# A change to a kernel

A Trainium2 kernel in Tile. Each change is traced through the code before it is run; then its result is given, and at the end why.

## The inputs

From the reference program:

~~~python
D_MODEL = 1024
BATCH = 1
SEQ = 512
DEPTH = 2
PLE_DIM = 256
HEAD_DIM = 64
SB_WIDTH = D_MODEL // 4
SB_HEADS = SB_WIDTH // HEAD_DIM
MLA_WIDTH = D_MODEL // 2
MLA_HEADS = MLA_WIDTH // HEAD_DIM
MLA_NOPE_DIM = 64
MLA_ROPE_DIM = 32
MLA_V_DIM = HEAD_DIM
MLA_Q_RANK = 384
MLA_KV_RANK = 256
CONV_WIDTH = D_MODEL // 4
CONV_K = 3
MIX_WIDTH = SB_WIDTH + MLA_WIDTH + CONV_WIDTH
IN_SIZES = (SB_WIDTH, SB_WIDTH, SB_WIDTH,
            MLA_Q_RANK, MLA_KV_RANK, MLA_ROPE_DIM,
            CONV_WIDTH, CONV_WIDTH, CONV_WIDTH)
IN_WIDTH = sum(IN_SIZES)
D_FF = 2816
Q_BLOCK = 128
ROPE_BASE = 10000.0
EPS = 1e-6
NEG_INF = -1e30
N_HEADS_A = 12
N_KV_A = 4
IDX_HEADS = 8
IDX_DIM = 64
IDX_ROPE_DIM = 32
TOPK_MAX = 256
DIL_PATTERNS = ((128, 1), (512, 4), (2048, 16))
HEADS_PER_DIL = 4
N_MEM_HEADS = 4
MEM_TOKENS = 256
D_FF_2 = ((8 * D_MODEL // 3 + 255) // 256) * 256
BLK = 128
ROPE_THETA = 10000.0
NEG = -1e30
A_IN = sum(A_SIZES)
B_IN = sum(B_SIZES)
def setup_inputs(seed=0):
    out = dict(first_inputs(seed))
    for name, value in second_inputs(seed + 1).items():
        if name != "x":
            out[name + "_2"] = value
    return out
def setup_inputs(seed=0):
    import zlib
    import numpy as np
    out = dict(_drawn_inputs(seed))
    spreads = {}
    factors = {'g_mla_q': 6.565,
     'g_mla_kv': 4.512,
     'g_ple_pre': 3.488,
     'l0_norm_mix_2': 7.922,
     'l0_norm_mem_2': 8.0,
     'l0_norm_ffn_2': 7.766,
     'l1_norm_mix_2': 8.0,
     'l1_norm_mem_2': 22.373,
     'l1_norm_ffn_2': 21.551}
    for name, (base, spread) in spreads.items():
        noise = np.random.default_rng([zlib.crc32(name.encode()), seed]).standard_normal(out[name].shape)
        drawn = base * np.exp(spread * noise) if base else spread * noise
        out[name] = __import__('jax').numpy.asarray(drawn.astype(out[name].dtype))
    for name, factor in factors.items():
        out[name] = (out[name] * factor).astype(out[name].dtype)
    return out
~~~

## The kernel

This version passes the check below. Parts that the changes do not touch are left out, as marked.

~~~python
from contextlib import ExitStack, nullcontext
import concourse.bass as bass
import concourse.tile as tile
from concourse import mybir
import concourse._compat as _compat
def _quiet(msg, *args, **kwargs):
    pass
_compat.warn_once_per_call_stack = _quiet
_compat.log.warn_once_per_call_stack = _quiet
try:
    bass.log.warn_once_per_call_stack = _quiet
except Exception:
    pass
# ... lines 14 to 17 left out
AF = mybir.ActivationFunctionType
ALU = mybir.AluOpType
AX = mybir.AxisListType
PS = bass.MemoryType.PSUM
NEG = -1e30
# ... lines 23 to 30 stand in the diff
SEL_W = 363
STARTED = (12, 13, 2, 0, 6)
HALF_A = (0, 256)
HALF_B = (256, 512)
GAINS1 = ["g_ffn1_pre", "g_ffn1_post", "g_mix_pre", "g_mix_post",
          "g_ffn2_pre", "g_ffn2_post", "g_ple_pre", "g_ple_post"]
GAINS2 = ["l0_norm_mix_2", "l0_norm_mem_2", "l0_norm_ffn_2",
          "l1_norm_mix_2", "l1_norm_mem_2", "l1_norm_ffn_2", "final_norm_2"]
def gain_columns():
# ... lines 40 to 47 left out
        n += 2
        cols["w_conv", i] = n
        n += 6
    for g in GAINS2:
        cols[g, 0] = n
# ... lines 53 to 82 stand in the diff
    def consume(self, m, p, r):
        net = self.net
        c0, c1 = r
        x = net.x[m][:, c0:c1]
        net.V.tensor_tensor(x, p[:, :c1 - c0], x, op=ALU.add)
        net.square_into(self.accs, m, x, r, m >= 6)
        net.S.activation(x, x, AF.Copy, scale=net.g("final_norm_2", 0, m))
    def stats(self, r):
        self.rc[r] = self.net.rstd_cols(self.accs, r, 1024, "at")
    def update(self, r):
        net = self.net
        c0, c1 = r
        net.spread(self.R, r, self.rc[r], "at")
        for k in range(8):
            x = net.x[k][:, c0:c1]
            (net.G if k % 3 == 2 else net.V).tensor_tensor(x, x, self.R[:, c0:c1], op=ALU.mult)
            if k % 2:
                net.nc.sync.dma_start(
                    net.t["out"][(k - 1) * 128:(k + 1) * 128, c0:c1].rearrange("(u p) t -> p u t", p=128),
                    net.x2[k // 2].rearrange("p (u t) -> p u t", u=2)[:, :, c0:c1])
class Net:
    def __init__(self, tc, t):
        self.tc, self.nc, self.t = tc, tc.nc, t
        nc = tc.nc
        self.T, self.S, self.V, self.G = nc.tensor, nc.scalar, nc.vector, nc.gpsimd
        self.n = 0
        self.stage = "s"
        self.tab = None
        self.gcol, _ = gain_columns()
    def nm(self, s):
        self.n += 1
        return f"{self.stage}_{s}_{self.n}"
    def tl(self, role, dt=F32):
        pool, tag, bufs = self.roles[role]
        return pool.tile([128, 512], dt, tag=tag, name=self.nm(tag), bufs=bufs)
    def two(self, role):
# ... lines 119 to 124 stand in the diff
            self.turn += 1
        return self.pp.tile([128, 512], F32, tag=tag, name=self.nm(tag), bufs=BANKS[tag])
    def set_mode(self, attention):
        self.cycle, self.turn = ATT_CYCLE if attention else FFN_CYCLE, 0
    def small(self, w=4):
        return self.pc.tile([128, w], F32, tag=f"sm{w}", bufs=48, name=self.nm("sm"))
    def g(self, name, i, k):
        c = self.gcol[name, i] + k
        return self.gt[:, c:c + 1]
    def split(self, h, l, src, scale=None, eng=None):
        if scale is None:
            self.S.copy(h, src)
            return (eng or self.V).tensor_tensor(l, src, h.bitcast(F32), op=ALU.subtract)
        else:
            self.S.activation(h, src, AF.Copy, scale=scale)
            self.V.scalar_tensor_tensor(l, src, scale, h.bitcast(F32), op0=ALU.mult, op1=ALU.subtract)
    def weights(self, src, nb, width=128):
        per = 512 // width
        res = []
        for b0 in range(0, nb, per):
            m = min(per, nb - b0)
            n = m * width
            raw = self.pw.tile([128, 512], F32, tag="raw", bufs=N_RAW, name=self.nm("raw"))
            self.nc.sync.dma_start(raw[:, :n].rearrange("p (b w) -> p b w", w=width), src[:, b0:b0 + m])
            h = self.pw.tile([128, 512], F32R, tag="wh", bufs=N_W, name=self.nm("wh"))
            l = self.pw.tile([128, 512], F32R, tag="wl", bufs=N_W, name=self.nm("wl"))
            self.S.copy(h[:, :n], raw[:, :n])
            self.w_eng.tensor_tensor(l[:, :n], raw[:, :n], h[:, :n].bitcast(F32), op=ALU.subtract)
            res += [(h[:, b * width:(b + 1) * width], l[:, b * width:(b + 1) * width]) for b in range(m)]
        return res
    def fm(self, name, m):
        a = self.t[name]
        return self.weights(a[m], a.shape[2])
    def mm3(self, out, wh, wl, xh, xl, start, stop):
        T = self.T
        T.matmul(out, wh, xh, start=start, stop=False)
        T.matmul(out, wh, xl, start=False, stop=False)
        T.matmul(out, wl, xh, start=False, stop=stop)
    def gemm_tile(self, out, w, X, r=FULL, off=0):
        n = len(X)
# ... lines 165 to 185 stand in the diff
            self.V.tensor_tensor(out[rows, :], p[rows, :], by[rows, :], op=ALU.mult)
        else:
            self.V.scalar_tensor_tensor(out[rows, :], p[rows, :], factor, by[rows, :], op0=ALU.mult, op1=ALU.mult)
    def gemm_tok(self, out, w, X, ts):
        n = len(X)
        T = self.T
# ... lines 192 to 197 left out
    def square_into(self, accs, j, src, r=FULL, fast=False):
        c0, c1 = r
        n = len(accs)
        acc = accs[j % n][:, c0:c1]
        if j < n:
            self.S.activation(acc, src, AF.Square)
        else:
            sq = self.tl("sq")[:, c0:c1]
            self.S.activation(sq, src, AF.Square)
            (self.V if fast or (n > 1 and j % 2) else self.G).tensor_tensor(acc, acc, sq, op=ALU.add)
    def rstd(self, accs, R, r, dim, tag, post=1.0):
        c0, c1 = r
        nb = (c1 - c0) // 128
        rc = self.rstd_cols(accs, r, dim, tag, post)
        self.spread(R, r, rc, tag)
        return rc
    def rstd_cols(self, accs, r, dim, tag, post=1.0):
        c0, c1 = r
        nb = (c1 - c0) // 128
        acc = accs[0]
        for other in accs[1:]:
            self.V.tensor_tensor(acc[:, c0:c1], acc[:, c0:c1], other[:, c0:c1], op=ALU.add)
        p = self.ps(tag)
        for b in range(nb):
            self.T.matmul(p[:, b:b + 1], acc[:, c0 + b * 128:c0 + (b + 1) * 128], self.ones[:, 0:1],
                          start=True, stop=True)
        return self.rsqrt(p[:, :nb], dim, post)
# ... lines 225 to 255 stand in the diff
        return R, cols
    def setup(self, tmp):
        nc, V, G, pc = self.nc, self.V, self.G, self.pc
        from concourse.masks import make_identity
        self.ident = pc.tile([128, 128], F32, name="ident")
# ... lines 261 to 267 left out
        _, ng = gain_columns()
# ... lines 269 to 275 left out
        G.affine_select(m2, m, pattern=[[-1, 128]], compare_op=ALU.is_ge, fill=-NEG, base=0, channel_multiplier=1)
# ... lines 277 to 279 left out
        G.affine_select(m3, m, pattern=[[-1, 128]], compare_op=ALU.is_gt, fill=NEG, base=0, channel_multiplier=1)
# ... lines 281 to 284 left out
        for a in (64, 96):
            V.tensor_tensor(self.dupr[:, a:a + 32], self.ident[:, 64:96], self.ident[:, 96:128], op=ALU.add)
# ... lines 287 to 289 left out
    def tables(self, role):
        V = self.V
        self.tab = {}
        pos = {}
        for name, src, c in (("latent", "positions", 0), ("index_cos", "positions_2", 5),
                             ("index_sin", "positions_2", 10), ("cos", "positions_2", 15),
                             ("sin", "positions_2", 20)):
            if src not in pos:
                pi = self.tl(role, I32)
                self.nc.scalar.dma_start(pi, self.t[src].to_broadcast([128, 512]))
                pos = {src: self.tl(role)}
                V.tensor_copy(pos[src], pi)
            col = lambda j: self.cst[:, c + j:c + j + 1]
            ang, n = self.tl(role), self.tl(role)
            V.tensor_scalar(ang, pos[src], col(0), None, op0=ALU.mult)
            big = 12582912.0
            V.tensor_scalar(n, ang, 0.15915494309189535, col(1), op0=ALU.mult, op1=ALU.add)
            V.tensor_scalar(n, n, big, big, op0=ALU.add, op1=ALU.subtract)
# ... lines 308 to 310 left out
            for cc in (c1, c2, c3):
                V.scalar_tensor_tensor(ang, n, -cc, ang, op0=ALU.mult, op1=ALU.add)
            V.tensor_scalar(ang, ang, col(2), 3.1415925, op0=ALU.add, op1=ALU.min)
            V.tensor_scalar(ang, ang, -3.1415925, None, op0=ALU.max)
            self.S.activation(ang, ang, AF.Sin)
            V.tensor_scalar(ang, ang, col(3), col(4), op0=ALU.mult, op1=ALU.add)
            self.tab[name] = self.tc.dram_tile([128, 512], F32, name=self.nm("tab"))
            self.nc.scalar.dma_start(self.tab[name], ang)
    def load_table(self, name, role):
        t = self.tl(role)
        self.nc.scalar.dma_start(t, self.tab[name])
        return t
    def ffn_up(self, X, started, wname, R, hid):
        V, S, G = self.V, self.S, self.G
        def finish(f, pg, pu):
            t = self.tl("m")
            V.tensor_tensor(t, pg, R, op=ALU.mult)
            S.activation(t, t, AF.Silu)
            G.tensor_tensor(t, t, R, op=ALU.mult)
            a = self.tl("m")
            V.tensor_tensor(a, pu, t, op=ALU.mult)
            return self.split(hid[f][0], hid[f][1], a)
        def proj(c):
            if c < len(started):
                return started[c]
            w = self.fm(wname, c)
            p = self.ps("mm")
            self.gemm_tile(p, w, X)
            return p
        for f in range(22):
            if f == 4 and self.tab is None:
                with self.tc.issue_after(last.ins):
# ... lines 343 to 383 stand in the diff
            self.V.tensor_tensor(self.x[m][:, c0:c1], p[:, :c1 - c0], self.x[m][:, c0:c1], op=ALU.add)
            self.split_x(X, gname, i, r, m)
        return consume
    def pair(self, role):
        t = self.tl(role, F32R)
        return t[:, 0:256], t[:, 256:512]
    def softmax_pair(self, n, ps, norm):
        V, S = self.V, self.S
        low, den, out = self.small(), self.small(), []
        for s, p in enumerate(ps):
            V.tensor_reduce(low[:, s:s + 1], p[:, :n], axis=AX.X, op=ALU.min)
            P = self.tl("m")
            S.activation(P[:, :n], p[:, :n], AF.Exp, bias=low[:, s:s + 1], scale=-1.0, accum_out=den[:, s:s + 1])
            out.append(P)
        V.reciprocal(den[:, 0:2], den[:, 0:2])
        for s, P in enumerate(out):
            if norm is S:
                S.activation(P[:, :n], P[:, :n], AF.Copy, scale=den[:, s:s + 1])
# ... lines 402 to 404 left out
    def score_pair(self, outs, q, k, qs, ks, rows, mask=None, first=True, last=True):
        T = self.T
        for qi, ki, start, stop in ((0, 0, first, False), (0, 1, False, False), (1, 0, False, last)):
            if qi == 1 and mask is not None:
                for o in outs:
                    T.matmul(o[:, mask[0]], self.identb, mask[1], start=False, stop=False)
            for o, qq, kk, (r0, r1) in zip(outs, q, k, rows):
                T.matmul(o, qq[qi][r0:r1, qs], kk[ki][r0:r1, ks], start=start, stop=stop)
    def pair_out(self, Ps, V, c, Y, hf, causal):
        S, T = self.S, self.T
# ... lines 415 to 417 left out
        for j in range(nj):
            q0 = 128 if causal and j == nj - 1 else 0
            t = self.ps("tr")
# ... lines 421 to 425 left out
            S.copy(halves(h, q0), halves(t, q0))
            self.V.tensor_tensor(halves(l, q0), halves(t, q0), halves(h, q0).bitcast(F32), op=ALU.subtract)
            pts.append((halves(h, q0), halves(l, q0), q0))
        out = self.ps("out")
        for j, (h, l, q0) in enumerate(pts):
            self.mm3(halves(out, q0), V[j][0][:, c:c + 128], V[j][1][:, c:c + 128], h, l, j == 0, j == nj - 1)
        for s in range(2):
            rows = slice(64 * s, 64 * s + 64)
            h, l = (y[rows, hf * 256:hf * 256 + 256] for y in Y)
            src = out[rows, s * 256:s * 256 + 256]
            S.copy(h, src)
            self.V.tensor_tensor(l, src, h.bitcast(F32), op=ALU.subtract)
    def causal_out(self, weights, V, c, Y, halves=(0, 1)):
        for hf in halves:
            self.pair_out([weights(i) for i in (2 * hf, 2 * hf + 1)], V, c, Y, hf, True)
    def causal_pair(self, q, k, rows, V, c, Y, masks=None, halves=(0, 1)):
        def weights(i):
            n = (i + 1) * 128
            outs = [self.ps(("mm", "at")[i % 2]) for _ in range(2)]
            mask = (slice(i * 128, n), self.maskq) if masks is None else (slice(0, n), masks[i])
            self.score_pair([o[:, :n] for o in outs], q, k, slice(i * 128, n), slice(0, n), rows, mask)
            return self.softmax_pair(n, outs, self.norm_eng(i))
        self.causal_out(weights, V, c, Y, halves)
    def norm_eng(self, i):
        return self.G if i < 3 else self.S
    def mem_kv(self, name, gname):
        accs = [self.tl("m"), self.tl("m")]
        X = []
        for k in range(8):
# ... lines 455 to 457 left out
            acc = accs[k % 2][:, 0:256]
            if k < 2:
                self.S.activation(acc, m, AF.Square)
            else:
                self.S.activation(sq, m, AF.Square)
                (self.V if k % 2 else self.G).tensor_tensor(acc, acc, sq, op=ALU.add)
            h, l = self.pair("memx")
            self.split(h, l, m, self.g(gname, 0, k))
            X.append((h, l))
        R = self.tl("m")
        rc = self.rstd(accs, R, (0, 256), 1024, "at")
        K = []
        for m in range(2):
            p = self.ps("mm")
            self.gemm_tile(p[:, :256], self.fm(name + "_k", m), X, (0, 256))
# ... lines 473 to 477 left out
        return K, self.tok_values("mem", name + "_v", X, [rc[:, 0:1], rc[:, 1:2]], 2)
    def mem_pair(self, q, K, V, m, Y):
        for hf in range(2):
            Ps = []
            for i in (2 * hf, 2 * hf + 1):
                outs = [self.ps("at") for _ in range(2)]
# ... lines 484 to 486 left out
            self.pair_out(Ps, V, m * 128, Y, hf, False)
    def tok_values(self, role, name, X, cols, n_tok, first=0, step=1):
        a = self.t[name]
        w = [b for c in range(2) for b in self.weights(a[first + c], 4, 256)]
        res = []
        for tok in range(n_tok):
            ts = slice(tok * 128, (tok + 1) * 128) if step == 1 else slice(tok, 512, step)
            p = self.ps("mm")
            self.gemm_tok(p[:, :256], w, X, ts)
            h, l = self.pair(role if isinstance(role, str) else role[tok])
# ... lines 497 to 499 left out
    def mix1(self, i, X, started):
        V, S, G, T = self.V, self.S, self.G, self.T
        w = f"w_in{i}"
        R, rcol = self.pre_stats("at")
        self.w_eng = G
        while len(started) < M_START:
            p = self.ps("mm")
            self.gemm_tile(p, self.fm(w, len(started)), X)
            started.append(p)
        self.set_mode(True)
        def proj(m):
            if m < len(started):
                return started[m]
            p = self.ps("mm")
            self.gemm_tile(p, self.fm(w, m), X)
            return p
        Y = [None] * 8
        qk = []
        for m in range(4):
# ... lines 519 to 522 left out
            self.split(h, l, t, None, G)
# ... lines 524 to 526 left out
        def latent(m0, n, gname):
            cs, accs = [], [self.tl("m"), self.tl("m")]
# ... lines 529 to 547 left out
        V.tensor_tensor(t, p, R, op=ALU.mult)
        V.tensor_tensor(t, t, tab, op=ALU.mult)
# ... lines 550 to 556 left out
        for m in range(2):
            Y[m] = self.two("y")
            q, k = qk[m], qk[2 + m]
            def weights(i):
                n = (i + 1) * 128
                zs = [self.ps("at") for _ in range(2)]
                self.score_pair([z[:, :n] for z in zs], (q, q), (k, k), slice(i * 128, n), slice(0, n),
                                ((0, 64), (64, 128)), (slice(i * 128, n), self.maskt))
                ws = []
                for z in zs:
                    w, c = self.tl("m"), self.tl("m")
                    S.activation(c[:, :n], z[:, :n], AF.Sigmoid, scale=-1.0)
                    S.activation(w[:, :n], z[:, :n], AF.Sigmoid)
                    rev = c[:, :n][:, ::-1]
                    V.tensor_tensor_scan(rev, rev, self.ones.to_broadcast([128, n]), 1.0, op0=ALU.mult, op1=ALU.mult)
                    V.tensor_tensor(w[:, :n - 1], w[:, :n - 1], c[:, 1:n], op=ALU.mult)
                    ws.append(w)
                return ws
# ... lines 575 to 596 left out
            p = self.ps("mm")
# ... lines 598 to 606 left out
                pk[0] = self.ps("mm")
# ... lines 608 to 615 left out
            pq = self.ps("mm")
# ... lines 617 to 630 left out
    def rope_tile(self, p, RC, RS, role, order=None, scale=None):
# ... lines 632 to 635 left out
        self.G.tensor_tensor(a, s, a, op=ALU.add)
# ... lines 637 to 651 left out
        self.G.tensor_tensor(C, C, R, op=ALU.mult)
        self.G.tensor_tensor(Sn, Sn, R, op=ALU.mult)
# ... lines 654 to 660 left out
    def mix2a(self, X, started):
        V, S, G, T = self.V, self.S, self.G, self.T
        R, rcol = self.pre_stats("at")
        self.w_eng = G
        while len(started) < L_START:
            p = self.ps("mm")
            self.gemm_tile(p, self.fm("l0_w_in", len(started)), X)
# ... lines 668 to 673 left out
            p = self.ps("mm")
            self.gemm_tile(p, self.fm("l0_w_in", m), X)
# ... lines 676 to 680 left out
        self.mul_from(a, p, R, rows=slice(64, 128))
# ... lines 682 to 705 left out
                outs = [self.ps("at") for _ in range(2)]
# ... lines 707 to 734 left out
        Y = [None] * 8
# ... lines 736 to 762 left out
    def mix2b(self, X):
        V, S, G, T = self.V, self.S, self.G, self.T
        R, rcol = self.pre_stats("at")
# ... lines 766 to 768 left out
            started[m] = self.ps("mm")
# ... lines 770 to 790 left out
            p = self.ps("mm")
            self.gemm_tile(p, self.fm("l1_w_in", m), X)
            return p
        Y = [None] * 4
        for m in range(2):
            Y[2 + m] = self.two("y")
            qm = self.mem_queries(proj(12 + m), R)
            self.mem_pair(qm, mem[0], mem[1], m, Y[2 + m])
        RC, RS = self.rope_tables("cos", "sin", R)
        heads = []
        for m in range(2):
            k3, qg = [], []
            for g in range(3):
                order = None if g == 0 else 4
                k3.append(self.rope_tile(proj(4 * g + 2 + m), RC, RS, "k", order))
                qg.append(self.rope_tile(proj(4 * g + m), RC, RS, "q", order, -0.125))
# ... lines 807 to 809 left out
        for m in range(2):
            Y[m] = self.two("q")
            self.dilated_out(heads[m], vs, m, Y[m])
        return Y
    def stat(self, w):
        return self.pa.tile([128, w], F32, tag=f"st{w}", bufs=4, name=self.nm("st"))
    def dilated_weights(self, qg, k3, sel, mask):
        V, S, T = self.V, self.S, self.T
        rows = ((0, 64), (64, 128))
        st = self.stat(64)
        v = st.rearrange("p (l q x c) -> p l q x c", l=2, q=2, x=2)
        P = [[], []]
        for i in range(4):
            n = slice(i * 128, (i + 1) * 128)
            outs = [self.ps("at") for _ in range(2)]
# ... lines 825 to 831 left out
            for s, o in enumerate(outs):
                c = 4 * s + i
                p = self.tl("p")
                if i:
                    V.tensor_reduce(st[:, c:c + 41:40], o.rearrange("p (x k) -> p x k", x=2), axis=AX.X, op=ALU.min)
# ... lines 837 to 839 left out
                for x, (c0, c1) in enumerate(((a0, 256), (256, 512))):
                    S.activation(p[:, c0:c1], o[:, c0:c1], AF.Exp, bias=v[:, x, 0, x, c:c + 1], scale=-1.0,
# ... lines 842 to 844 left out
        q = self.ps("at")
# ... lines 846 to 857 left out
        low, w, f = self.stat(16), self.stat(32), self.stat(32)
        lv = low.rearrange("p (l c) -> p l c", l=2)
        wv, fv = (t.rearrange("p (l x c) -> p l x c", l=2, x=2) for t in (w, f))
        V.tensor_tensor(lv, v[:, :, 0, 0, :], v[:, :, 0, 1, :], op=ALU.min)
        for x in range(2):
            V.tensor_tensor(fv[:, :, x, :], lv, v[:, :, 0, x, :], op=ALU.subtract)
# ... lines 864 to 866 left out
        V.tensor_tensor(lv, wv[:, :, 0, :], wv[:, :, 1, :], op=ALU.add)
        V.reciprocal(low, low)
        for x in range(2):
            V.tensor_tensor(fv[:, x, x, :], fv[:, x, x, :], lv[:, x, :], op=ALU.mult)
        for s in range(2):
            for i, p in enumerate(P[s]):
                c = 4 * s + i
                for x, (c0, c1) in enumerate(((0 if i else 128, 256), (256, 512))):
                    (V, V)[x].tensor_scalar(p[:, c0:c1], p[:, c0:c1], fv[:, x, x, c:c + 1], None, op0=ALU.mult)
        return P
    def dilated_out(self, P, vs, m, Y):
        T, S, V = self.T, self.S, self.V
        c = slice(m * 128, m * 128 + 128)
        pts = []
        for j in range(4):
            for blocks in ([(P[s][j], 128) if b == 0 else (P[s][j + 1], 0) if j < 3 else None
                            for s in range(2) for b in range(2)],
                           [(P[s][j], 256 + 128 * g) for g in range(2) for s in range(2)]):
                t = self.ps("tr")
                for b, blk in enumerate(blocks):
                    if blk is not None:
                        T.transpose(t[:, b * 128:(b + 1) * 128], blk[0][:, blk[1]:blk[1] + 128], self.ident)
                own = lambda x: x if blocks[1] is not None else x.rearrange("p (s q) -> p s q", s=2)[:, :, 0:128]
                h, l = self.two("pt")
                S.copy(own(h), own(t))
                V.tensor_tensor(own(l), own(t), own(h).bitcast(F32), op=ALU.subtract)
                pts.append((h, l))
        by_res = [self.ps("mm") for _ in range(2)]
        out = [self.ps("out"), self.ps("at")]
        heads = lambda x, n: x.rearrange("p (s q) -> p s q", s=2)[:, :, n * 128:n * 128 + 128]
        for j in range(4):
            h, l = pts[2 * j + 1]
            o = by_res[j // 2][:, j % 2 * 256:j % 2 * 256 + 256]
            for g in (1, 2):
                k = slice(g * 256 - 256, g * 256)
                self.mm3(o, vs[g][j][0][:, c], vs[g][j][1][:, c], h[:, k], l[:, k], g == 1, g == 2)
            h, l = pts[2 * j]
            v = vs[0][j][0][:, c], vs[0][j][1][:, c]
            if j == 0:
                self.mm3(out[0], *v, h, l, True, False)
            else:
                self.mm3(heads(out[j // 2], j % 2), *v, heads(h, 0), heads(l, 0), False, j % 2 == 1)
                if j < 3:
                    self.mm3(heads(out[(j + 1) // 2], (j + 1) % 2), *v, heads(h, 1), heads(l, 1), j == 1, False)
        y = self.tl("e")
        for s in range(2):
            r = slice(64 * s, 64 * s + 64)
            for b in range(2):
                S.copy(y[r, :].rearrange("p (j r) -> p r j", r=4)[:, 2 * b:2 * b + 2, :],
                       by_res[b][r, :].rearrange("p (r s j) -> p r s j", r=2, s=2)[:, :, s, :])
        for s in range(2):
            r = slice(64 * s, 64 * s + 64)
            for b in range(2):
                yb = y[r, b * 256:b * 256 + 256]
                V.tensor_tensor(yb, out[b][r, s * 256:s * 256 + 256], yb, op=ALU.add)
        self.split(*Y, y)
    def class_columns(self):
        p = self.ps("at")
        for r in range(4):
            self.T.matmul(p[:, r:r + 1], self.accs[0][:, r:512:4], self.ones[:, 0:1], start=True, stop=True)
        rc = self.rsqrt(p[:, :4], 1024)
        return [rc[:, r:r + 1] for r in range(4)]
    def ffn_phase(self, X, started, wname, i, post, nxt, start):
        self.stage = f"{wname}_{i}"
        self.w_eng = self.V
        if started is None:
            started = self.gemm_start(False, f"{wname}_gu", 0, N_START, X)
        with ExitStack() as st:
            ph = st.enter_context(self.tc.tile_pool(name=self.nm("hid"), bufs=1, reuse_waits="tile"))
            self.roles = dict(self.base_roles, yg=(ph, "yg", 6))
            hid = [(ph.tile([128, 512], F32R, name=self.nm("hh")), ph.tile([128, 512], F32R, name=self.nm("hl")))
                   for _ in range(22)]
# ... lines 939 to 947 stand in the diff
                fin.stats(HALF_B)
                fin.update(HALF_B)
                return None, None
            X2 = self.new_X()
            self.ffn_down(hid, f"{wname}_dn", self.plain_consumer(X2, nxt, 0))
            return X2, None
    def attn_pools(self, st, roles):
        self.pa = st.enter_context(self.tc.tile_pool(name=self.nm("att"), bufs=1, reuse_waits="tile"))
        self.w_eng = self.V
        self.roles = dict(self.base_roles)
        for role, n in roles.items():
            self.roles[role] = self.roles[n] if isinstance(n, str) else (self.pa, role, n)
    def run(self):
        tc, nc = self.tc, self.nc
        S, V, G = self.S, self.V, self.G
        with ExitStack() as top:
            self.pc = top.enter_context(tc.tile_pool(name="const", bufs=1))
            self.pw = top.enter_context(tc.tile_pool(name="w", bufs=1))
            self.px = top.enter_context(tc.tile_pool(name="x", bufs=1))
            self.base_roles = {"X": (self.px, "X", 16), "m": (self.px, "m", 8), "sq": (self.px, "sq", 2)}
            self.roles = self.base_roles
            self.x2 = [self.px.tile([128, 1024], F32, name=f"x{k}") for k in range(4)]
# ... lines 970 to 976 stand in the diff
                    nc.sync.dma_start(self.x[item], self.t["x"][item])
                else:
                    c, half = divmod(item - 8, 2)
                    ws[c] += self.weights(self.t["ffn10_gu"][c][:, 4 * half:4 * half + 4], 4)
            self.pp = top.enter_context(tc.tile_pool(name="psum", bufs=1, space=PS))
            X = self.new_X()
            for k in range(8):
                self.split_x(X, "g_ffn1_pre", 0, FULL, k)
            self.stage = "ffn10_0"
            self.set_mode(False)
            started = []
            for w in ws:
                started.append(self.ps("mm"))
# ... lines 990 to 1010 stand in the diff
                with ExitStack() as st:
                    if l == 0:
                        self.attn_pools(st, dict(e=5, k=4, tb=2, v=4, mem=4, q=12, memx="q", sc=3, y=4, pt=12))
                    else:
                        self.attn_pools(st, dict(p=16, memx="p", k=6, mem="k", q=6, e=5, y=8, pt=8, tb="m"))
                    Y = self.mix2a(X, started) if l == 0 else self.mix2b(X)
                    X2 = self.new_X()
                    order = (6, 7, 0, 1, 2, 3, 4, 5) if l == 0 else (2, 3, 0, 1)
                    self.out_tiles(lambda m: self.fm(f"l{l}_w_out", m), Y, order,
# ... lines 1020 to 1022 left out
    def ple_phase(self, X, started, i, nxt, start):
        nc, V, S, G = self.nc, self.V, self.S, self.G
        self.stage = f"ple{i}"
        self.w_eng = self.V
        with ExitStack() as st:
# ... lines 1028 to 1034 stand in the diff
                t = self.tl("m")
                V.tensor_tensor(t[:, c0:c1], p[:, :c1 - c0], R[:, c0:c1], op=ALU.mult)
                S.activation(t[:, c0:c1], t[:, c0:c1], AF.Sigmoid)
                if len(yg) <= m:
                    yg.append(self.tl("yg"))
                e = pr[m]
                G.tensor_tensor(e[:, c0:c1], t[:, c0:c1], e[:, c0:c1], op=ALU.mult)
                self.square_into(accs, m, e[:, c0:c1], r, m >= 6)
                S.activation(yg[m][:, c0:c1], e[:, c0:c1], AF.Copy, scale=self.g("g_ple_post", i, m))
# ... lines 1044 to 1051 left out
            for c in range(2):
                w = self.weights(self.t[f"ple_proj{i}"][c], 8)
                for m in range(4):
                    p = self.ps("mm")
                    self.gemm_tile(p, w, P, FULL, m * 2)
                    t = pa.tile([128, 512], F32, name=self.nm("pr"))
                    S.copy(t, p)
                    pr.append(t)
# ... lines 1060 to 1080 stand in the diff
def _fm(w):
    import numpy as np
    k, m = w.shape
    if m % 128:
        w = np.concatenate([w, np.zeros((k, 128 - m % 128), w.dtype)], axis=1)
# ... lines 1086 to 1094 left out
def _layout(t):
# ... lines 1096 to 1105 left out
    for i in range(2):
        for n in ("1", "2"):
            d[f"ffn{n}{i}_gu"] = gate_up(t[f"w{n}_gate"][i], t[f"w{n}_up"][i])
            d[f"ffn{n}{i}_dn"] = _fm(t[f"w{n}_down"][i])
        w = t["w_in"][i]
        z64 = np.zeros((1024, 64), w.dtype)
        d[f"w_in{i}"] = _fm(np.concatenate(
# ... lines 1113 to 1122 left out
        d[f"w_out{i}"] = _fm(t["w_out"][i])
        d[f"ple_gate{i}"] = _fm(t["w_ple_gate"][i])
        d[f"ple_proj{i}"] = _group(_fm(t["w_ple_proj"][i]), 4)
    for l in range(2):
        w = t[f"l{l}_w_gate_up_2"]
        d[f"l{l}_gu"] = gate_up(w[:, :2816], w[:, 2816:])
        d[f"l{l}_dn"] = _fm(t[f"l{l}_w_down_2"])
# ... lines 1130 to 1136 left out
    d["l0_w_in"] = _fm(np.concatenate(
# ... lines 1138 to 1162 left out
    def put(c, freq, cos, mult, add=0.0):
# ... lines 1164 to 1167 left out
        cst[:, c + 4] = add
# ... lines 1169 to 1186 left out
    d["mask16"] = np.where(ok, 0.0, -NEG).astype(np.float32)
    return d
def kernel(**inputs):
    import numpy as np
    import concourse.bacc as bacc
# ... lines 1192 to 1198 stand in the diff
    aps["out"] = nc.dram_tensor("out_0_dram", (1024, 512), F32, kind="ExternalOutput").ap()
    with tile.TileContext(nc, schedule_with_timeline_sim=True) as tc:
        Net(tc, aps).run()
    r = run_bass_kernel_spmd(nc, [arrays], core_ids=[0])
    return np.ascontiguousarray(r.results[0]["out_0_dram"].T).reshape(1, 512, 1024)
~~~

## The check

Each version is built for the chip and then run in the instruction-level simulator with its race detector on. The run must end, and the outputs must be finite and agree with the reference within bounds. A version can fail by a data race, a semaphore race, a deadlock, NaN or inf, wrong values, a read of memory that it has not written, or a refusal by the build. The simulator fills memory that was never written with NaN and refuses most reads of bytes that still belong to an earlier tile. Tile gives a tile its slot at its first write; tiles of one tag take their slots in the order in which the code first writes them, while other ready work may be reordered; a deadlock over slots is found when the kernel is built. The race detector takes semaphore waits and drains, with what follows from them, as order. Queue order serves between TensorE's matmuls and transposes, except in the row-tile case below; on another engine it does not order a compute instruction's write after an earlier compute instruction's read, whatever the distance. It also counts as data races, when nothing orders them, two engines on one PSUM bank and 32-partition quadrant, reads included; two matmuls from different row tiles of one tiling mode into one bank and quadrant; and two Pool instructions in which different Q7 cores both read or both write the same 16 partitions, the cores being counted from each operand's start partition. A wait on an engine's compute instruction covers its earlier compute instructions. Most reads of SBUF or PSUM bytes last written under another tensor's name are refused, padding included.

## Change 1, to the kernel above

~~~diff
--- before.py
+++ after.py
@@ -23,8 +23,8 @@
 EPS = 1e-6
 FULL = (0, 512)
 FULL_SLICE = slice(0, 512)
-N_RAW, N_W = 3, 6
-N_START = 3
+N_RAW, N_W = 3, 9
+N_FIRST, N_START = 3, 4
 ORDER = (0, 8, 1, 2, 9, 3, 10, 4, 5, 11, 6, 7, 12, 13)
 M_START, L_START = 6, 5
 B0, B1, BQ, BM, BH = 4, 4, 4, 4, 3
@@ -53,30 +53,52 @@
         n += 8
     return cols, n
 class PostNorm:
-    def __init__(self, net, gname, i, role, factor, nxt, nxt_i):
+    def __init__(self, net, gname, i, role, factor, nxt, nxt_i, start):
         self.net, self.gain, self.role, self.factor, self.nxt = net, (gname, i), role, factor, (nxt, nxt_i)
         self.yg, self.accs, self.rc = [], [net.tl("m")], {}
         self.X = None
+        _, self.name, self.m0, n = self.start = start
+        self.ws = [[] for _ in range(n)]
+        self.todo = [(c, h) for h in range(2) for c in range(n)]
+    def load(self, n=1):
+        net = self.net
+        for _ in range(n):
+            if self.todo:
+                c, h = self.todo.pop(0)
+                self.ws[c] += net.weights(net.t[self.name][self.m0 + c][:, 4 * h:4 * h + 4], 4)
     def consume(self, m, p, r):
         net = self.net
         c0, c1 = r
         if len(self.yg) <= m:
             self.yg.append(net.tl(self.role(m)))
+        net.square_into(self.accs, m, p[:, :c1 - c0], r, m >= 6)
         net.S.activation(self.yg[m][:, c0:c1], p[:, :c1 - c0], AF.Copy, scale=net.g(*self.gain, m))
-        net.square_into(self.accs, m, p[:, :c1 - c0], r, m >= 6)
     def stats(self, r):
         self.rc[r] = self.net.rstd_cols(self.accs, r, 1024, "at", self.factor)
+    def spread(self, r):
+        self.R = self.net.spread_bank(r, self.rc[r], "at")
     def update(self, r):
         net = self.net
+        V = net.V
         c0, c1 = r
         if self.X is None:
-            self.X, self.R = net.new_X(), net.tl("m")
-        net.spread(self.R, r, self.rc[r], "at")
+            self.X = net.new_X()
+        R, low = self.R, None
         for k in range(8):
-            y = self.yg[k][:, c0:c1]
-            net.V.tensor_tensor(y, y, self.R[:, c0:c1], op=ALU.mult)
-            net.G.tensor_tensor(net.x[k][:, c0:c1], net.x[k][:, c0:c1], y, op=ALU.add)
-            net.split_x(self.X, *self.nxt, r, k)
+            y, x = self.yg[k][:, c0:c1], net.x[k][:, c0:c1]
+            V.tensor_tensor(y, y, R, op=ALU.mult)
+            V.tensor_tensor(x, y, x, op=ALU.add)
+            h, l = (t[:, c0:c1] for t in self.X[k])
+            g = net.g(*self.nxt, k)
+            net.S.activation(h, x, AF.Copy, scale=g)
+            if k:
+                self.low(*low)
+            low = (l, x, g, h)
+            if k == 7:
+                self.low(*low)
+            yield k
+    def low(self, l, x, g, h):
+        self.net.V.scalar_tensor_tensor(l, x, g, h.bitcast(F32), op0=ALU.mult, op1=ALU.subtract)
 class FinalNorm:
     def __init__(self, net):
         self.net, self.accs, self.R, self.rc = net, [net.tl("m")], net.tl("m"), {}
@@ -119,6 +141,8 @@
         return self.tl(role, F32R), self.tl(role, F32R)
     def pe_order(self, on=True):
         return self.tc.manual_schedule(engines={mybir.EngineType.PE}) if on else nullcontext()
+    def late_order(self, on=True):
+        return self.tc.manual_schedule(engines={mybir.EngineType.PE, mybir.EngineType.DVE}) if on else nullcontext()
     def ps(self, tag):
         if tag == "mm":
             tag = self.cycle[self.turn % len(self.cycle)]
@@ -165,21 +189,42 @@
         c0, c1 = r
         for k in range(n):
             self.mm3(out, *w[off + k], X[k][0][:, c0:c1], X[k][1][:, c0:c1], k == 0, k == n - 1)
-    def gemm_start(self, attention, name, m0, n, X, post=None, ws=None):
+    def gemm_start(self, attention, name, m0, n, X):
         self.set_mode(attention)
-        ws = ws or [self.fm(name, m0 + c) for c in range(n)]
+        ws = [self.fm(name, m0 + c) for c in range(n)]
         pss = [self.ps("mm") for _ in ws]
         with self.pe_order():
             for r in (HALF_A, HALF_B):
-                c0, c1 = r
                 for k in range(len(X)):
-                    for p, w in zip(pss, ws):
-                        self.mm3(p[:, c0:c1], *w[k], X[k][0][:, c0:c1], X[k][1][:, c0:c1],
-                                 k == 0, k == len(X) - 1)
-                    if post is not None and r == HALF_A and k == 1:
-                        post.stats(HALF_B)
-                    if post is not None and r == HALF_A and k == 4:
-                        post.update(HALF_B)
+                    self.start_step(pss, ws, X, r, k)
+        return pss
+    def start_step(self, pss, ws, X, r, k):
+        c0, c1 = r
+        for p, w in zip(pss, ws):
+            self.mm3(p[:, c0:c1], *w[k], X[k][0][:, c0:c1], X[k][1][:, c0:c1], k == 0, k == len(X) - 1)
+    def late_start(self, post, consume_last):
+        attention, _, _, n = post.start
+        self.set_mode(attention)
+        pss = None
+        for k in post.update(HALF_A):
+            if k in (1, 2):
+                post.load()
+            if k == 3:
+                consume_last()
+                post.load(100)
+            if pss is None:
+                pss = [self.ps("mm") for _ in range(n)]
+            if k:
+                self.start_step(pss, post.ws, post.X, HALF_A, k - 1)
+            if k == 4:
+                post.stats(HALF_B)
+            if k == 6:
+                post.spread(HALF_B)
+        self.start_step(pss, post.ws, post.X, HALF_A, 7)
+        for k in post.update(HALF_B):
+            if k:
+                self.start_step(pss, post.ws, post.X, HALF_B, k - 1)
+        self.start_step(pss, post.ws, post.X, HALF_B, 7)
         return pss
     def mul_from(self, out, p, by, factor=None, rows=slice(0, 128)):
         if factor is None:
@@ -225,31 +270,30 @@
     def rsqrt(self, p, dim, post=1.0):
         n = p.shape[1]
         v, rc = self.small(), self.small()
-        self.V.tensor_scalar(v[:, :n], p, 1.0 / dim, EPS, op0=ALU.mult, op1=ALU.add)
+        f = post ** -2.0
+        self.V.tensor_scalar(v[:, :n], p, f / dim, f * EPS, op0=ALU.mult, op1=ALU.add)
         self.G.tensor_tensor(rc[:, :n], v[:, :n], self.mhalf[:, :n], op=ALU.pow)
-        if post != 1.0:
-            rp = self.small()
-            self.V.tensor_scalar(rp[:, :n], rc[:, :n], post, None, op0=ALU.mult)
-            rc = rp
         return rc
-    def spread(self, R, r, rc, tag):
+    def spread_bank(self, r, rc, tag):
         c0, c1 = r
         q = self.ps(tag)
         for b in range((c1 - c0) // 128):
             self.T.matmul(q[:, b * 128:(b + 1) * 128], rc[:, b:b + 1].to_broadcast([128, 128]),
                           self.ident, start=True, stop=True)
-        self.S.copy(R[:, c0:c1], q[:, :c1 - c0])
+        return q[:, :c1 - c0]
+    def spread(self, R, r, rc, tag):
+        self.S.copy(R[:, r[0]:r[1]], self.spread_bank(r, rc, tag))
     def new_X(self, n=8):
         return [self.two("X") for _ in range(n)]
     def split_x(self, X, gname, i, r, k):
         c0, c1 = r
         self.split(X[k][0][:, c0:c1], X[k][1][:, c0:c1], self.x[k][:, c0:c1], self.g(gname, i, k))
     def pre_stats(self, tag, ranges=(HALF_A, HALF_B)):
-        accs, R = [self.tl("m"), self.tl("m")], self.tl("m")
+        accs, R = [self.tl("m")], self.tl("m")
         cols = []
         for r in ranges:
             for k in range(8):
-                self.square_into(accs, k, self.x[k][:, r[0]:r[1]], r)
+                self.square_into(accs, k, self.x[k][:, r[0]:r[1]], r, True)
             rc = self.rstd(accs, R, r, 1024, tag)
             cols += [rc[:, b:b + 1] for b in range((r[1] - r[0]) // 128)]
         self.accs = accs
@@ -343,41 +387,75 @@
                     self.tables("yg")
             last = finish(f, proj(2 * f), proj(2 * f + 1))
     def ffn_down(self, hid, wname, consume, post=None):
-        for m in range(8):
+        def products(p, w, k, r):
+            c0, c1 = r
+            self.mm3(p[:, :c1 - c0], *w[k], hid[k][0][:, c0:c1], hid[k][1][:, c0:c1], k == 0, k == 21)
+        for m in range(7 if post is not None else 8):
             w = self.fm(wname, m)
-            for r in ((HALF_A, HALF_B) if post is not None and m == 7 else (FULL,)):
+            p = self.ps("mm")
+            for k in range(22):
+                products(p, w, k, FULL)
+            consume(m, p, FULL)
+        if post is None:
+            return None
+        w = self.fm(wname, 7)
+        starts = hasattr(post, "load")
+        if starts:
+            post.load(N_W - 6)
+        p = self.ps("mm")
+        for k in range(22):
+            products(p, w, k, HALF_A)
+        with self.late_order() if starts else self.pe_order():
+            consume(7, p, HALF_A)
+            p = self.ps("mm")
+            for k in range(22):
+                products(p, w, k, HALF_B)
+                if k == 5:
+                    post.stats(HALF_A)
+                if k == 12:
+                    post.spread(HALF_A) if starts else post.update(HALF_A)
+                if starts and k in (6, 10, 14):
+                    post.load()
+            if starts:
+                return self.late_start(post, lambda: consume(7, p, HALF_B))
+            consume(7, p, HALF_B)
+    def out_tiles(self, w_fn, Y, order, consume, post=None):
+        def products(p, w, r):
+            c0, c1 = r
+            for j, k in enumerate(order):
+                self.mm3(p[:, :c1 - c0], *w[k], Y[k][0][:, c0:c1], Y[k][1][:, c0:c1], j == 0, j == len(order) - 1)
+                yield j
+        for m in range(5 if post is not None else 8):
+            w = w_fn(m)
+            p = self.ps("mm")
+            for _ in products(p, w, FULL):
+                pass
+            consume(m, p, FULL)
+        if post is None:
+            return None
+        ws = {}
+        for m in (5, 6, 7):
+            ws[m] = w_fn(m)
+            p = self.ps("mm")
+            for _ in products(p, ws[m], HALF_A):
+                pass
+            if m < 7:
+                consume(m, p, HALF_A)
+        post.load(N_W - 6)
+        with self.late_order():
+            consume(7, p, HALF_A)
+            for m in (5, 6, 7):
                 p = self.ps("mm")
-                c0, c1 = r
-                with self.pe_order(r == HALF_B):
-                    for k in range(22):
-                        self.mm3(p[:, :c1 - c0], *w[k], hid[k][0][:, c0:c1], hid[k][1][:, c0:c1], k == 0, k == 21)
-                        if r == HALF_B and k == 5:
-                            post.stats(HALF_A)
-                        if r == HALF_B and k == 12:
-                            post.update(HALF_A)
-                consume(m, p, r)
-    def out_tiles(self, w_fn, Y, order, consume, post=None):
-        todo = [(m, FULL) for m in range(8)]
-        if post is not None:
-            todo[5:] = [(m, r) for r in (HALF_A, HALF_B) for m in (5, 6, 7)]
-        ws = {}
-        with ExitStack() as st:
-            for m, r in todo:
-                if m not in ws:
-                    ws[m] = w_fn(m)
-                w = ws[m]
-                p = self.ps("mm")
-                c0, c1 = r
-                if (m, r) == (5, HALF_B):
-                    st.enter_context(self.pe_order())
-                for j, k in enumerate(order):
-                    self.mm3(p[:, :c1 - c0], *w[k], Y[k][0][:, c0:c1], Y[k][1][:, c0:c1],
-                             j == 0, j == len(order) - 1)
-                    if (m, r, j) == (5, HALF_B, 5):
+                for j in products(p, ws[m], HALF_B):
+                    if (m, j) == (5, 5):
                         post.stats(HALF_A)
-                    if (m, r, j) == (6, HALF_B, 4):
-                        post.update(HALF_A)
-                consume(m, p, r)
+                    if (m, j) == (6, 4):
+                        post.spread(HALF_A)
+                    if (m, j) in ((6, 1), (7, 0), (7, 3)):
+                        post.load()
+                if m < 7:
+                    consume(m, p, HALF_B)
+            return self.late_start(post, lambda: consume(7, p, HALF_B))
     def plain_consumer(self, X, gname, i):
         def consume(m, p, r):
             c0, c1 = r
@@ -939,9 +1017,9 @@
             R = self.pre_stats("at", (HALF_A, HALF_B) if self.tab else (FULL,))[0]
             self.ffn_up(X, started, f"{wname}_gu", R, hid)
             if post is not None:
-                pn = PostNorm(self, post, i, lambda m: "m" if m < 2 else "yg", 0.5, nxt, i)
-                self.ffn_down(hid, f"{wname}_dn", pn.consume, pn)
-                return pn.X, self.gemm_start(*start, pn.X, pn)
+                pn = PostNorm(self, post, i, lambda m: "m" if m < 2 else "yg", 0.5, nxt, i, start)
+                started = self.ffn_down(hid, f"{wname}_dn", pn.consume, pn)
+                return pn.X, started
             if nxt is None:
                 fin = FinalNorm(self)
                 self.ffn_down(hid, f"{wname}_dn", fin.consume, fin)
@@ -970,7 +1048,7 @@
             self.x = [self.x2[k // 2][:, k % 2 * 512:k % 2 * 512 + 512] for k in range(8)]
             with tc.tile_pool(name="setup", bufs=1, reuse_waits="tile") as tmp:
                 self.setup(tmp)
-            ws = [[] for _ in range(N_START)]
+            ws = [[] for _ in range(N_FIRST)]
             self.w_eng = V
             for item in ORDER:
                 if item < 8:
@@ -990,21 +1068,22 @@
                 self.gemm_tile(started[-1], w, X)
             for i in range(2):
                 X, started = self.ffn_phase(X, started, f"ffn1{i}", i, "g_ffn1_post", "g_mix_pre",
-                                            (False, f"w_in{i}", 0, 3))
+                                            (False, f"w_in{i}", 0, N_START))
                 self.stage = f"mix{i}"
                 with ExitStack() as st:
                     self.attn_pools(st, dict(e=7, y=8, q=12, vs=4, c=12, pt=8))
                     Y = self.mix1(i, X, started)
                     self.w_eng = self.V
-                    pn = PostNorm(self, "g_mix_post", i, lambda m: "q", 1.0, "g_ffn2_pre", i)
-                    self.out_tiles(lambda m: self.fm(f"w_out{i}", m), Y, (6, 7, 0, 1, 2, 3, 4, 5), pn.consume, pn)
-                    X, started = pn.X, self.gemm_start(False, f"ffn2{i}_gu", 0, N_START, pn.X, pn)
+                    pn = PostNorm(self, "g_mix_post", i, lambda m: "q", 1.0, "g_ffn2_pre", i,
+                                  (False, f"ffn2{i}_gu", 0, N_START))
+                    started = self.out_tiles(lambda m: self.fm(f"w_out{i}", m), Y, (6, 7, 0, 1, 2, 3, 4, 5), pn.consume, pn)
+                    X = pn.X
                 X, started = self.ffn_phase(X, started, f"ffn2{i}", i, "g_ffn2_post", "g_ple_pre",
                                             (False, f"ple_gate{i}", 0, N_START))
                 if i == 0:
                     nxt, start = ("g_ffn1_pre", 1), (False, "ffn11_gu", 0, N_START)
                 else:
-                    nxt, start = ("l0_norm_mix_2", 0), (False, "l0_w_in", 0, 3)
+                    nxt, start = ("l0_norm_mix_2", 0), (False, "l0_w_in", 0, N_START)
                 X, started = self.ple_phase(X, started, i, nxt, start)
             for l in range(2):
                 self.stage = f"l{l}mix"
@@ -1028,7 +1107,7 @@
             pa = st.enter_context(self.tc.tile_pool(name=self.nm("ple"), bufs=1, reuse_waits="tile"))
             self.roles = dict(self.base_roles, yg=(pa, "yg", 8))
             R = None
-            pn = PostNorm(self, "g_ple_post", i, None, 1.0, nxt[0], nxt[1])
+            pn = PostNorm(self, "g_ple_post", i, None, 1.0, nxt[0], nxt[1], start)
             yg, accs = pn.yg, pn.accs
             def finish(m, p, r):
                 c0, c1 = r
@@ -1060,21 +1139,33 @@
             R = self.pre_stats("at")[0]
             for m, p in enumerate(started):
                 finish(m, p, FULL)
+            def gate(m, w, r):
+                p = self.ps("mm")
+                self.gemm_tile(p[:, :r[1] - r[0]], w, X, r)
+                return p
+            for m in range(len(started), 5):
+                finish(m, gate(m, self.fm(f"ple_gate{i}", m), FULL), FULL)
             ws = {}
-            with ExitStack() as order:
-                for m, r in [(m, FULL) for m in range(len(started), 5)] + [(m, r) for r in (HALF_A, HALF_B) for m in (5, 6, 7)]:
-                    if m not in ws:
-                        ws[m] = self.fm(f"ple_gate{i}", m)
-                    p = self.ps("mm")
-                    if (m, r) == (5, HALF_B):
-                        order.enter_context(self.pe_order())
-                    if (m, r) == (6, HALF_B):
+            for m in (5, 6, 7):
+                ws[m] = self.fm(f"ple_gate{i}", m)
+                p = gate(m, ws[m], HALF_A)
+                if m < 7:
+                    finish(m, p, HALF_A)
+            pn.load(N_W - 6)
+            with self.late_order():
+                finish(7, p, HALF_A)
+                for m in (5, 6, 7):
+                    p = gate(m, ws[m], HALF_B)
+                    if m == 5:
                         pn.stats(HALF_A)
-                    if (m, r) == (7, HALF_B):
-                        pn.update(HALF_A)
-                    self.gemm_tile(p[:, :r[1] - r[0]], ws[m], X, r)
-                    finish(m, p, r)
-            return pn.X, self.gemm_start(*start, pn.X, pn)
+                    else:
+                        pn.load()
+                    if m == 6:
+                        pn.spread(HALF_A)
+                    if m < 7:
+                        finish(m, p, HALF_B)
+                started = self.late_start(pn, lambda: finish(7, p, HALF_B))
+                return pn.X, started
 BANKS = {"mm": 3, "at": 2, "tr": 2, "out": 1}
 ATT_CYCLE = ("mm",)
 FFN_CYCLE = ("mm", "tr", "mm", "tr", "mm", "out")
@@ -1192,7 +1283,7 @@
     from concourse.bass_utils import run_bass_kernel_spmd
     t = {k: np.asarray(v) for k, v in inputs.items()}
     arrays = {f"in_{k}_dram": np.ascontiguousarray(v) for k, v in _layout(t).items()}
-    nc = bacc.Bacc("TRN2", target_bir_lowering=False, num_devices=1)
+    nc = bacc.Bacc("TRN2", target_bir_lowering=False, num_devices=1, dynamic_dma_scratch_size=1024)
     aps = {}
     for k, a in arrays.items():
         aps[k[3:-5]] = nc.dram_tensor(k, a.shape, mybir.dt.from_np(a.dtype), kind="ExternalInput").ap()
~~~

### Trace

**Step 1. The hunks in order.**
- Constants: `wh` and `wl` go from 6 to 9 slots each; `N_START` goes from 3 to 4, and the first FFN keeps 3 through `N_FIRST`.
- PostNorm: prefetches start weights (`load`), squares before scaling, keeps R in an `at` PSUM bank, and `update` becomes a generator on V.
- `late_order`: manual order on PE and DVE.
- `gemm_start` loses `post`; `start_step` and `late_start` are new.
- `rsqrt` folds `post` into v; `spread_bank` is split out; `pre_stats` uses one `m` accumulator on V.
- `ffn_down`, `out_tiles` and the PLE gates are rewritten around `late_start`.
- Callers pass `start`; the Bacc scratch becomes 1024.

**Step 2. Arithmetic of rsqrt.** With f = post^-2, v = f*(p/dim + EPS), and v^-0.5 = post*(p/dim + EPS)^-0.5. For post = 0.5, f = 4 and the factor is 0.5. The value is the same as before.

**Step 3. Are all start weights loaded before use?** `todo` is (0,0),(1,0),(2,0),(3,0),(0,1)...(3,1), eight entries. In `ffn_down`, `post.load(N_W - 6)` takes 3, k = 6, 10, 14 take 3, and late_start k = 1, 2 take 2, which makes 8. Step 0 runs at k = 1 and reads `ws[c][0]` for four c, so it needs the first four entries, already present. Step 4 runs at k = 5 and needs the second halves, all present after k = 2. `out_tiles` makes 3+3+2. PLE makes 3, then one at m = 6 and one at m = 7, two in late_start, and the last through `post.load(100)` at k = 3. No index falls outside a list.

**Step 4. Do nine weight slots suffice under fixed DVE order?** For FFN tile 7, 22 blocks make 6 tiles, plus 3 gives 9. The load at k = 6 needs the tile of blocks 0..3, whose last reader is HALF_B k = 3, earlier on PE. The load at k = 10 needs blocks 4..7, done at k = 7; k = 14 needs 8..11. The two in late_start need 12..19, done before the block's products end. `out_tiles` has 3x2 tiles plus 3: its load at (6,1) needs w5, finished, and later ones need w5, w6 and w7 in turn. PLE is alike; its eighth load takes w7's slot after gate 7 HALF_B. No load waits on a later PE instruction. `gemm_start` with four columns of 8 blocks needs 8 tiles, below 9.

**Step 5. Can the `at` banks lock?** Two slots exist. stats A takes one, and V's `tensor_scalar` frees it. spread A takes the other and is held by `R` until k = 7 of update A. stats B, at k = 4, takes the first, freed by its own `tensor_scalar`. spread B at k = 6 comes before the k = 7 read of R, so could it need R's bank? The bank of stats B is free by then. Even a wait for the bank of R would end, as DVE k = 7 needs nothing from spread B. `R, low = self.R, None` captures the A bank before `spread` rebinds `self.R`.

**Step 6. The mm cycle against the unconsumed p.** p for tile 7 HALF_B is live until k = 3, while pss is written from k = 1 with tags mm, tr, mm, tr. In the FFN, turns reach 44 after up, 51 after seven down tiles; A gets index 3 (tr) and B index 4 (mm). Two mm remain for pss, and both tr come free. The mix phase uses only mm: tiles 5 and 6 are consumed, so two of three slots return. Were there a clash, consume reads p only on S, outside the fixed order. In PLE, with no bank taken in the omitted lines, gate 7 B lands on mm as well. A clash there would wait on finish's V read of p at k = 3, and no V instruction up to it needs a start product.

**Step 7. PLE with four started banks.** started holds mm, tr, mm, tr. The eight projections then draw mm, out, mm, tr: the fourth needs a tr bank, and both are held until finish's `V.tensor_tensor(t..., p..., R...)`, which is written later in the code. Is that a deadlock? That multiply needs R from `pre_stats`, which reads `self.x` and uses `at` banks, neither dependent on the projection. PE is not under manual order here, so the ready statistics can go ahead. The t tiles also need `m` slots: R, two accumulators and four t make 7 of 8. G's read of `pr[3]` follows the release of p and holds nothing that the projection wants. This closes on reordering, though some lines between are left out.

**Step 8. The new X.** 16 slots; first writes run h0, h1, l0, h2, l1. In PLE, the old X is read last by gate 7 HALF_B, earlier on PE than every start step. Step k-1 follows `self.low(*low)` for k-1 in trace; step 7 follows the low at k == 7. Every operand is written before its matmul.

**Step 9. Values and dependencies.** consume_last at k = 3 precedes stats B at k = 4, and spread B follows. update B starts after update A ends. yg for all k and both halves is written. HALF_B's start flag clears bits over the bank, as the Trainium skill's PSUM page says, but HALF_A's accumulation is already finished in that bank by fixed PE order.

**Step 10. Operands.** `tensor_tensor(y, y, R)` has one PSUM input, legal on VectorE by that page. `low` uses the same form as `split`. pow stays on G with SBUF operands.

**Step 11. FinalNorm.** It has no `load`, so `starts` is false, `pe_order` is used, and its ordinary `update` runs at k = 12. `consume(7, p, HALF_B)` precedes the caller's `fin.stats(HALF_B)`.

**Step 12. pre_stats and space.** With one accumulator, j = 0 writes it and 1..7 add; `self.accs[0]` holds the sum for `class_columns`. Six more 2 KiB tiles add 12 KiB per partition. The scratch shrinks; the SBUF page gives 16 KiB as its usual carveout, and 1024 bytes would return 15 KiB. All printed DMAs are on sync or scalar, which need no Pool ring.

**Step 13. Later phases.** mix1 extends 4 to 6 with tags mm and out, the same six banks as before; mix2a extends to 5. ffn_up consumes started in pairs.

**Step 14. Forecast.** No fault followed to an end. The riskiest place is slot waiting, under the fixed PE and DVE order and above all for the started tr banks in PLE; the riskiest new access, the bank-resident R, is closed by its capture and by two `at` slots. A build deadlock is the residual risk; a pass is forecast.

Verdict before the run: it passes the check (chance of passing: 77 in 100).

### Result

The version passed the check. It also gave the right result on a Trainium2 chip.

## Why change 1 passed

A near version read memory that it had not written, or went out of bounds:

~~~text
RuntimeError: Attempt to read data for sbuf tensor ffn10_0_X_638_3100 (id: 597) accessed memory that's potentially conflicting with
  - s_X_22_158 (line 139, 
~~~

From that version to this one:

~~~diff
--- before.py
+++ after.py
@@ -223,5 +223,7 @@
         self.start_step(pss, post.ws, post.X, HALF_A, 7)
         for k in post.update(HALF_B):
-            self.start_step(pss, post.ws, post.X, HALF_B, k)
+            if k:
+                self.start_step(pss, post.ws, post.X, HALF_B, k - 1)
+        self.start_step(pss, post.ws, post.X, HALF_B, 7)
         return pss
     def mul_from(self, out, p, by, factor=None, rows=slice(0, 128)):
~~~

The place most easily broken is the lag inside `update`. On trip k it writes `h` on S, then `if k: self.low(*low)` writes the low half of tile k-1. The low half of tile k is still pending at the yield, except at k = 7. A start matmul reads both halves, so the caller must run one tile behind. `self.start_step(pss, post.ws, post.X, HALF_B, k - 1)` under `if k:`, then the call with 7 after the loop, does this.

The near version passed `k`. At k = 0 its products read `X[0][1][:, 256:512]`, which no instruction had yet written under that name, and the same held through k = 6. The new X reuses the 16 `X` slots, so those columns still held the old tile. The message fits: `ffn10_0_X_638_3100` was read over bytes of `s_X_22_158`. That the tile is a low half is likely; the message does not say which half. The rule, that most reads of another tile's bytes are refused, comes from the check, and the message shows it for this read.

The trace in hindsight. The forecast was right. Step 8 decided it: "Step k-1 follows `self.low(*low)` for k-1 in trace; step 7 follows the low at k == 7" is exactly what the near version broke. 

Recounted and holding: eight prefetch entries; nine tiles for the last down tile (6 + 3); turns 44 and 51, giving tr then mm; seven of eight `m` slots in PLE; 12 KiB for six new weight tiles.

Step 7 rested on reordering and left-out lines, and step 12 guessed that the smaller scratch returns 15 KiB. The successful build settles the deadlock and space doubts as outcomes, without confirming that mechanism.

To carry over. When a generator delays one write by a trip and its caller consumes tiles at each yield, list what is already written at the first, a middle and the last yield, and check that the caller's index lags equally in every loop.
